# A change to a kernel

A Trainium2 kernel in raw Bass. Each change is traced through the code before it is run; then its result is given, and at the end why.

## The inputs

From the reference program:

~~~python
D_MODEL = 1024
BATCH = 1
SEQ = 512
DEPTH = 2
GRID_W = 64
CTX_LEN = 256
N_MIXERS = 4
GROUP_WIDTH = D_MODEL // N_MIXERS
D_MIX = N_MIXERS * GROUP_WIDTH
HEAD_DIM = 64
BLOCK = 128
ROPE_THETA = 10000.0
EPS = 1e-6
NEG_INF = -1e30
N_MOD = 6
A_HEADS = GROUP_WIDTH // HEAD_DIM
A_KV_HEADS = 2
WINDOW = 128
POOL_SIZES = (2, 4, 8, 16)
POOL_GROUP = GROUP_WIDTH // len(POOL_SIZES)
C_NOPE = 64
C_ROPE = 32
C_V = 64
C_HEADS = GROUP_WIDTH // C_V
C_Q_RANK = D_MODEL // 4
C_KV_RANK = D_MODEL // 8
D_HEADS = GROUP_WIDTH // HEAD_DIM
D_KV_HEADS = 2
D_FF = -(-(8 * D_MODEL) // (3 * 256)) * 256
IN_WIDTHS = (A_HEADS * HEAD_DIM, A_KV_HEADS * HEAD_DIM, A_KV_HEADS * HEAD_DIM,
             GROUP_WIDTH,
             C_Q_RANK, C_KV_RANK, C_ROPE,
             D_HEADS * HEAD_DIM, D_KV_HEADS * HEAD_DIM, D_KV_HEADS * HEAD_DIM)
IN_SPLITS = tuple(int(v) for v in np.cumsum(IN_WIDTHS)[:-1])
IN_WIDTH = int(sum(IN_WIDTHS))
_drawn_inputs = setup_inputs
def setup_inputs(seed: int = 0) -> dict:
    key = jax.random.key(seed)
    ks = jax.random.split(key, 23)
    f32 = jnp.float32
    L, D = DEPTH, D_MODEL
    def nrm(k, shape, scale):
        return jax.random.normal(k, shape, f32) * scale
    def gain(k, shape):
        return 1.0 + 0.02 * jax.random.normal(k, shape, f32)
    return {
        'x': nrm(ks[0], (BATCH, SEQ, D), 1.0),
        'c': nrm(ks[1], (BATCH, D), 1.0),
        'ctx': nrm(ks[2], (BATCH, CTX_LEN, D), 1.0),
        'c_ctx': nrm(ks[3], (D,), 1.0),
        'w_ada': nrm(ks[4], (L, D, N_MOD * D), 0.5 * D ** -0.5),
        'b_ada': nrm(ks[5], (L, N_MOD * D), 0.02),
        'g_pre1': gain(ks[6], (L, D)),
        'g_post1': gain(ks[7], (L, D)),
        'w_in': nrm(ks[8], (L, D, IN_WIDTH), D ** -0.5),
        'a_sink': nrm(ks[9], (L, A_HEADS), 1.0),
        'pool_w': nrm(ks[10], (L, len(POOL_SIZES), POOL_GROUP, POOL_GROUP), POOL_GROUP ** -0.5),
        'pool_scale': gain(ks[11], (L, GROUP_WIDTH)),
        'c_gq': gain(ks[12], (L, C_Q_RANK)),
        'c_wuq': nrm(ks[13], (L, C_Q_RANK, C_HEADS * (C_NOPE + C_ROPE)), C_Q_RANK ** -0.5),
        'c_gkv': gain(ks[14], (L, C_KV_RANK)),
        'c_wukv': nrm(ks[15], (L, C_KV_RANK, C_HEADS * (C_NOPE + C_V)), C_KV_RANK ** -0.5),
        'd_gq': gain(ks[16], (L, HEAD_DIM)),
        'd_gk': gain(ks[17], (L, HEAD_DIM)),
        'w_out': nrm(ks[18], (L, D_MIX, D), D_MIX ** -0.5),
        'g_pre2': gain(ks[19], (L, D)),
        'g_post2': gain(ks[20], (L, D)),
        'w_gu': nrm(ks[21], (L, D, 2 * D_FF), D ** -0.5),
        'w_down': nrm(ks[22], (L, D_FF, D), D_FF ** -0.5),
    }
def setup_inputs(seed=0):
    import zlib
    import numpy as np
    out = dict(_drawn_inputs(seed))
    spreads = {}
    factors = {'g_pre1': 7.058,
     'g_post1': 6.791,
     'a_sink': 8.0,
     'pool_scale': 7.3,
     'c_gq': 8.0,
     'c_gkv': 8.0,
     'd_gq': 8.0,
     'd_gk': 8.0,
     'g_pre2': 5.314,
     'g_post2': 7.2}
    for name, (base, spread) in spreads.items():
        noise = np.random.default_rng([zlib.crc32(name.encode()), seed]).standard_normal(out[name].shape)
        drawn = base * np.exp(spread * noise) if base else spread * noise
        out[name] = jnp.asarray(drawn.astype(out[name].dtype))
    for name, factor in factors.items():
        out[name] = (out[name] * factor).astype(out[name].dtype)
    return out
~~~

## The kernel

This version passes the check below. Parts that the changes do not touch are left out, as marked.

~~~python
from contextlib import ExitStack
import concourse.bass as bass
from concourse import mybir
F32 = mybir.dt.float32
F32R = mybir.dt.float32r
BF16 = mybir.dt.bfloat16
ALU = mybir.AluOpType
ACT = mybir.ActivationFunctionType
AX = mybir.AxisListType
LAYERS = 2
P = 128
D = 1024
DC = D // P
CTX, LAT = 256, 512
TOK = CTX + LAT
NB = TOK // P
CB = CTX // P
FF = 2816
FG = (8, 8, 6)
N_IN, N_OUT = 14, DC
TILES = N_IN + N_OUT + sum(2 * j + DC for j in FG)
(VA, VD, CQ0, CQ1, CKV, KR, QD0, QD1, KD, QA0, QA1, KA, UB0, UB1) = range(N_IN)
EPS = 1e-6
PAD = 8
PW = PAD + CTX + 2 * PAD + LAT + PAD
ADA = 48
ADA_FIRST = DC
ADA_MID = 3 * DC
ADA_G = 4
MID_SLOTS = 3
MID_EARLY = {9: 3, 10: 2}
MID_TILES = (3, 2, 3, 2, 3, 2, 2, 2)
LATE = ADA_FIRST + ADA_MID
NG = 4 * DC
PB_ADA = NG
PPS = PB_ADA + ADA
PGQ, PGKV, PDGQ, PDGK, PSINK = PPS + 2, PPS + 4, PPS + 5, PPS + 6, PPS + 7
NPAR = PSINK + 4
KID, KMEAN = 0, P
KINV = KMEAN + 5
KEDGE = KINV + 2
NCONST = KEDGE + 2 * 4 * PAD
RHD, RC = 0, 2
HEADS = ([("D", 8 + h, 18 + h // 2, 2 + h // 2, 64, 12 + h) for h in range(4)]
         + [("C", 4 + h, 14 + h, 4 + h, 96, 8 + h) for h in range(4)]
         + [("A", h, 12 + h // 2, h // 2, 64, h) for h in range(4)])
NH = len(HEADS)
SCALE = {"A": 64 ** -0.5, "C": 96 ** -0.5, "D": 64 ** -0.5}
KEYS = (0, 2, 3, 4, 5, 1)
AUX = ([("sum", "pre1"), ("bc", "pre1"), ("sum", "cq"), ("bc", "cq"), ("sum", "ckv"), ("bc", "ckv"),
        ("sum", "qd0")] + [("lq", h) for h in range(4)] + [("bc", "qd0"), ("sum", "qd1")]
       + [("lk", h) for h in range(4)] + [("lv", 0), ("lv", 1), ("sum", "kd"), ("bc", "qd1"), ("bc", "kd")])
AUX2 = [("sum", "post1"), ("bc", "post1"), ("sum", "pre2"), ("bc", "pre2")]
AUX3 = [("sum", "post2"), ("bc", "post2")]
NORMS = ["pre1", "cq", "ckv", "qd0", "qd1", "kd", "post1", "pre2", "post2"]
def query_blocks(l):
    return list(range(CB if l == LAYERS - 1 else 0, NB))
def query_range(l, h, kb):
    t0 = CTX if l == LAYERS - 1 else 0
    if kb < CB:
        return t0, TOK
    if HEADS[h][0] != "A":
        return CTX, TOK
    j = kb - CB
    return CTX + P * max(j - 1, 0), CTX + P * min(j + 2, LAT // P)
def key_spans(h, b):
    if b < CB:
        return [(0, 0, CTX, [])]
    if HEADS[h][0] != "A":
        return [(0, 0, 512, []), (512, 512, TOK - 512, [])]
    first, end = max(b - 1, CB), min(b + 2, NB)
    spans = [(0, 0, CTX, [])]
    for j in range(first, end, 2):
        n = min(2, end - j)
        masks = [(CTX + (jj - first) * P, "before" if jj < b else "after") for jj in range(j, j + n) if jj != b]
        spans.append((CTX + (j - first) * P, j * P, n * P, masks))
    return spans
def keys_read(h, b):
    c0, _, n, _ = key_spans(h, b)[-1]
    return c0 + n
def product_order(l):
    qb = query_blocks(l)
    def alternate(keys):
        return [((k[0], l, *k[1:]), 2 + n % 2) for n, k in enumerate(keys)]
    order = alternate(AUX)
    if l == 0:
        order.insert(1, (("ada", l), 1))
    order += [(("tile", l, i), i % 2) for i in range(N_IN)]
    order += [(("max", l, 0, b), 3) for b in qb] + [(("negm", l, 0), 3)]
    for h in range(NH):
        for j in range(len(KEYS)):
            order.append((("s", l, h, j), j % 2))
            if h + 1 < NH and 2 <= j < 5:
                order += [(("max", l, h + 1, b), 3) for b in qb[2 * (j - 2):2 * (j - 1)]]
        if h + 1 < NH:
            order.append((("negm", l, h + 1), 3))
        order.append((("o", l, h), 2))
        if h == 0:
            order += [(("pool", l, c), 3) for c in range(2)]
    order += [(("tile", l, N_IN + m), m % 2) for m in range(N_OUT)] + alternate(AUX2)
    order += [(("tile", l, N_IN + N_OUT + f), f % 4) for f in range(TILES - N_IN - N_OUT)]
    return order + alternate(AUX3)
def psum_plan():
    plan, uses, numbers = {}, [0] * 4, {}
    for l in range(LAYERS):
        for key, slot in product_order(l):
            plan[key] = (slot, uses[slot])
            uses[slot] += 1
            if key[0] not in ("tile", "o"):
                numbers[key] = len(numbers) + 1
    return plan, numbers
PLAN, AUXN = psum_plan()
def build(nc, x_t, cond, cond_t, ada_first, ada_t, stream, params, wuq_t, wukv_t, pool_w, consts, consts_b, rope_t, out_t):
    ctx = ExitStack()
    with ctx:
        def sem(name):
            return ctx.enter_context(nc.semaphore(name))
        used = [nc.sbuf_base + (-nc.sbuf_base) % 32]
        def sb(name, shape, dt=F32, at=None):
            size = 2 if dt == BF16 else 4
            for s in shape[1:]:
                size *= s
            here = used[0] if at is None else at
            if at is None:
                used[0] = here + size + (-size) % 32
            return nc.alloc_sbuf_tensor_at(name, shape, dt, offset=here)
        xT = sb("xT", [P, DC, TOK])
        h_hi = sb("h_hi", [P, DC, TOK], F32R)
        h_lo = sb("h_lo", [P, DC, TOK], F32R)
        w_raw = sb("w_raw", [P, 2, DC, P])
        w_hi = sb("w_hi", [P, 2, DC, P], F32R)
        w_lo = sb("w_lo", [P, 2, DC, P], F32R)
        work = sb("work", [P, 6, PW])
        par = sb("par", [P, LAYERS, NPAR])
        mod = sb("mod", [P, LAYERS * ADA, 2])
        coef = sb("coef", [P, LAYERS, 4, DC, 2])
        kf = sb("kf", [P, NCONST])
        kb16 = sb("kb16", [P, 4, P], BF16)
        negmax = sb("negmax", [P, NB])
        stat = sb("stat", [P, 2, 2 * NB])
        sink8 = sb("sink8", [P, LAYERS, 4])
        adacc = sb("adacc", [P, ADA_G, 2])
        silu_t = sb("silu_t", [P, DC, 2])
        eps = sb("eps", [P, 1])
        tick = sb("tick", [P, 2])
        phase = used[0]
        QK = sb("QK", [P, 20, TOK])
        V = sb("V", [P, NB, 9, P])
        wuq_at = used[0]
        wuq = sb("wuq", [P, 2, 384])
        cast_rows = sb("cast_rows", [P, 2, TOK], BF16, at=wuq_at)
        negm_diag = sb("negm_diag", [P, TOK], BF16)
        rope_at = used[0]
        rope_tab = sb("rope_tab", [P, 4, LAT])
        windows_ab = sb("windows_ab", [P, 2, PW], at=rope_at)
        assert 2 * PW <= 4 * LAT
        wukv = sb("wukv", [P, 512])
        poolw = sb("poolw", [P, 2, P])
        assert used[0] <= nc.sbuf_usable_end, used[0]
        ada_w = sb("ada_w", [P, DC, DC, P], at=phase)
        ada_rows = sb("ada_rows", [P, ADA_FIRST, D], at=phase + 4 * DC * D)
        cond0 = sb("cond0", [P, 2, D], at=phase + 8 * DC * D)
        mid_at = phase + 4 * 4 * TOK
        ada_mid = sb("ada_mid", [P, MID_SLOTS, D], at=mid_at)
        mid_scrap = sb("mid_scrap", [P, D], at=mid_at + 4 * MID_SLOTS * D)
        cond_mid = sb("cond_mid", [P, 2, D], at=mid_at + 4 * (MID_SLOTS + 1) * D)
        assert mid_at + 4 * (MID_SLOTS + 3) * D <= phase + 4 * 12 * TOK
        used[0] = phase
        act_hi = sb("act_hi", [P, FG[0], TOK], F32R)
        act_lo = sb("act_lo", [P, FG[0], TOK], F32R)
        y = sb("y", [P, DC, TOK])
        assert used[0] <= nc.sbuf_usable_end
# ... lines 173 to 175 left out
        silu_rows = nc.dram_tensor("silu_rows", (1, 2, D), F32, kind="Internal").ap()
        ps = [ctx.enter_context(nc.psum_tensor(f"ps{i}", [P, 1024], F32)) for i in range(4)]
# ... lines 178 to 212 left out
        casts, max_done, diag_ready = sem("casts"), sem("max_done"), sem("diag_ready")
        head_done = sem("head_done")
        x_new = sem("x_new")
        prod_step = sem("prod_step")
# ... lines 217 to 220 left out
        def filled(eng, key):
            if key[0] == "tile":
                eng.wait_ge(tile_done, key[1] * TILES + key[2] + 1)
            else:
                eng.wait_ge(aux_done, AUXN[key])
        def read(eng, key):
            slot, use = PLAN[key]
            eng.wait_ge(read_out[slot], use + 1)
        def pt(key):
            return ps[PLAN[key][0]]
        def reads(key):
            return read_out[PLAN[key][0]]
        def nid(l, name):
            return l * len(NORMS) + NORMS.index(name)
        def streams(t0):
            return [(slice(CTX, TOK), 0)] + ([(slice(0, CTX), 1)] if t0 == 0 else [])
        def t0_of(l, name):
            return CTX if l == LAYERS - 1 and name in ("qd0", "qd1", "cq", "post1", "pre2", "post2") else 0
        def heads_in(name):
            return 2 if name in ("qd0", "qd1", "kd") else 1
        def scratch(c):
            return work[:, c, 0:TOK]
        RAW = {"cq": [QK[:, 0, :], QK[:, 1, :]], "ckv": [QK[:, 2, :]],
               "qd0": [QK[:, 9, :]], "qd1": [QK[:, 11, :]], "kd": [QK[:, 19, :]]}
        SQ = {"cq": [0, 1], "ckv": [2], "qd0": [0], "qd1": [1], "kd": [2]}
        MEAN = {"pre1": 0, "post1": 0, "pre2": 0, "post2": 0, "cq": 1, "ckv": 2, "qd0": 3, "qd1": 3, "kd": 3}
        B_ROW = {name: 0 if name == "kd" else 3 for name in NORMS}
        SWAP_ROW = (4, 1)
        def sq_count(l, name, n):
            return (4 * l + ("pre1", "post1", "pre2", "post2").index(name)) * DC + n
        def rope_count(l, n):
            return 2 * (6 * l + n)
        def norm_scaled(l, name, n):
            per = [("pre1", DC), ("cq", 2), ("ckv", 1), ("qd0", 1), ("qd1", 1), ("kd", 1), ("pre2", DC)]
            total = l * sum(k for _, k in per)
            for who, k in per:
                if who == name:
                    return total + n
                total += k
        COEFS = 4 * LAYERS
# ... lines 261 to 274 left out
            def lowrank_weights(l):
                sp.dma_start(wuq[:, :, :], wuq_t[l]).then_inc(lora_in, 16)
                sp.dma_start(wukv[:, :], wukv_t[l]).then_inc(lora_in, 16)
                sp.dma_start(poolw[:, :, :], pool_w[l]).then_inc(lora_in, 16)
                sp.dma_start(rope_tab[:, :, :], rope_t).then_inc(lora_in, 16)
# ... lines 280 to 315 left out
            def link(ins):
                steps[0] += 1
                ins.then_inc(pool_step, 1)
                pool.wait_ge(pool_step, steps[0])
# ... lines 320 to 340 left out
            def add_squares(l, name):
                t0 = t0_of(l, name)
                total = work[:, 2, t0:TOK]
                for c in range(1, DC - 2):
                    pool.wait_ge(sq_ready, sq_count(l, name, c + 1))
                    if c > 1:
                        pool.wait_ge(pool_sum, pool_sums[0])
                    nc.gpsimd.tensor_tensor(total, total, work[:, c % 2, t0:TOK], ALU.add).then_inc(pool_sum, 1)
                    pool_sums[0] += 1
# ... lines 350 to 356 left out
                def splits(first, end):
                    with pool.Fori(first // 2, end // 2) as i:
                        for n in range(2):
                            split(i * 2 + (base + n), n, i * 16 + 16 * (base // 2 + 1), i * 2 + (base + n - 1))
# ... lines 361 to 380 left out
        def _(act):
# ... lines 382 to 384 left out
            def link(ins):
                steps[0] += 1
                ins.then_inc(act_step, 1)
                act.wait_ge(act_step, steps[0])
            def act_square(out, in_):
                nc.scalar.activation(out, in_, ACT.Square).then_inc(sq_ready, 1)
# ... lines 391 to 410 left out
            def scale_y(l, name, which, chunks):
                t0 = t0_of(l, name)
                for c in chunks:
                    for cols, s in streams(t0):
                        nc.scalar.activation(y[:, c, cols], y[:, c, cols], ACT.Copy,
                                             scale=coef[:, l, which, c, s:s + 1]).then_inc(y_scaled, 1)
# ... lines 417 to 435 left out
            def shifts(l, name, which):
                t0 = t0_of(l, name)
                norm = 2 * l + (name == "pre2")
                for c in range(DC):
                    act.wait_ge(scaled, norm_scaled(l, name, c + 1))
                    for cols, s in streams(t0):
                        nc.scalar.activation(h_hi[:, c, cols], work[:, 4 + c % 2, cols], ACT.Identity,
                                             bias=mod[:, l * ADA + which * DC + c, s:s + 1]).then_inc(hi_ready, 1)
            def raw_and_square(l, i, name, c):
                key = ("tile", l, i)
                t0 = t0_of(l, name)
                n = TOK - t0
                filled(act, key)
                nc.scalar.activation(RAW[name][c][:, t0:TOK], pt(key)[:, 0:n], ACT.Copy).then_inc(act_step, 1)
                steps[0] += 1
                nc.scalar.activation(scratch(SQ[name][c])[:, t0:TOK], pt(key)[:, 0:n],
                                     ACT.Square).then_inc(reads(key), 1)
# ... lines 453 to 469 left out
            for l in range(LAYERS):
                last = l == LAYERS - 1
                if l == 0:
                    def x_ready(c):
                        act.wait_ge(x_in[c // 4], 16)
                        if c == 4:
                            act.wait_ge(cond_in, 16)
                            nc.scalar.activation(cond0[:, :, :], cond0[:, :, :], ACT.Silu).then_inc(silu_done, 1)
                            act.wait_ge(silu_done, 2)
                            act.dma_start(silu_rows, cond0[0:1, :, :]).then_inc(silu_saved, 16)
# ... lines 480 to 493 left out
                    act.wait_ge(aux_done, AUXN[("sum", l, "pre1")])
                raw_and_square(l, CQ0, "cq", 0)
                raw_and_square(l, CQ1, "cq", 1)
                raw_and_square(l, CKV, "ckv", 0)
                rms(l, "cq")
                key = ("tile", l, KR)
                filled(act, key)
                nc.scalar.activation(QK[64:96, 14, :], pt(key)[0:32, 0:TOK], ACT.Copy).then_inc(reads(key), 1)
                rms(l, "ckv")
                act.wait_ge(aux_done, AUXN[("sum", l, "cq")])
                raw_and_square(l, QD0, "qd0", 0)
                for h in range(3):
                    act.wait_ge(krope_ready, l + 1)
                    nc.scalar.activation(QK[64:96, 15 + h, :], QK[64:96, 14, :], ACT.Copy).then_inc(krope_spread, 1)
                raw_and_square(l, QD1, "qd1", 0)
                rms(l, "qd0")
                tq = CTX if last else 0
                for h in range(4):
                    key = ("lq", l, h)
                    filled(act, key)
                    nc.scalar.activation(QK[0:96, 4 + h, tq:TOK], pt(key)[0:96, 0:TOK - tq],
                                         ACT.Copy).then_inc(reads(key), 1)
                act.wait_ge(aux_done, AUXN[("sum", l, "ckv")])
                raw_and_square(l, KD, "kd", 0)
                swap_halves(QK[:, 9, :], QK[:, 8, :], QK[:, 9, :], CTX, False,
                            lambda: act.wait_ge(scaled, norm_scaled(l, "qd0", 1)))
                rms(l, "qd1")
                for h in range(4):
                    key = ("lk", l, h)
                    filled(act, key)
                    nc.scalar.activation(QK[0:64, 14 + h, :], pt(key)[0:64, 0:TOK],
                                         ACT.Copy).then_inc(reads(key), 1)
                for c in range(2):
                    key = ("lv", l, c)
                    filled(act, key)
                    b0, b1 = (0, 4) if c == 0 else (4, NB)
                    nc.scalar.activation(
                        V[:, b0:b1, 4:8, 64:P],
                        pt(key)[:, 0:256 * (b1 - b0)].rearrange("p (b h d) -> p b h d", h=4, d=64),
                        ACT.Copy).then_inc(reads(key), 1)
                rms(l, "kd")
                def swap_tile(i, even):
                    key = ("tile", l, i)
                    off = 0 if last and i != KA else CTX
                    if i == QA0:
                        act.wait_ge(aux_done, AUXN[("lv", l, 1)])
                    swap_halves(pt(key), QK[:, even, :], QK[:, even + 1, :], off, off == CTX,
                                lambda: filled(act, key))
                swap_tile(QA0, 0)
                swap_halves(QK[:, 11, :], QK[:, 10, :], QK[:, 11, :], CTX, False,
                            lambda: act.wait_ge(scaled, norm_scaled(l, "qd1", 1)))
                swap_halves(QK[:, 19, :], QK[:, 18, :], QK[:, 19, :], CTX, False,
                            lambda: act.wait_ge(scaled, norm_scaled(l, "kd", 1)))
                swap_tile(QA1, 2)
                swap_tile(KA, 12)
                for c in range(2):
                    key = ("tile", l, UB0 + c)
                    dst = work[:, 3 if c == 0 else 2, :]
                    filled(act, key)
                    if c == 0:
                        act.wait_ge(aux_done, AUXN[("bc", l, "kd")])
                    act.wait_ge(pads, 2 * l + c + 1)
                    if not last:
                        link(nc.scalar.activation(dst[:, PAD:PAD + CTX], pt(key)[:, 0:CTX], ACT.Copy))
                    nc.scalar.activation(dst[:, 3 * PAD + CTX:3 * PAD + TOK], pt(key)[:, CTX - tq:TOK - tq],
                                         ACT.Copy).then_inc(reads(key), 1)
                n_q = TOK - tq
                def negmax_row(h):
                    kind, q, _, _, rows, _ = HEADS[h]
                    key = ("negm", l, h)
                    filled(act, key)
                    ins = nc.scalar.activation(QK[rows:rows + 1, q, tq:TOK], pt(key)[rows:rows + 1, 0:n_q], ACT.Copy)
                    if kind == "A":
                        link(ins)
                        act.wait_ge(head_done, l * NH // 2 + 1)
                        half = slice(64 * (h % 2), 64 * (h % 2) + 64)
                        s = PSINK + h - (NH - 4)
                        ins = nc.scalar.activation(work[half, 2 + h // 2 % 2, 0:n_q], pt(key)[half, 0:n_q], ACT.Exp,
                                                   bias=par[half, l, s:s + 1], scale=SCALE[kind])
                    ins.then_inc(reads(key), 1)
                def mid_load(n):
                    if n < ADA_MID:
                        if n >= MID_SLOTS:
                            act.wait_ge(ada_used, 2 * (ADA_FIRST + n - MID_SLOTS + 1))
                        act.dma_start(ada_mid[:, n % MID_SLOTS, :], ada_t[ADA_FIRST + n]
                                      ).then_inc(ada_mid_in[n % MID_SLOTS], 16)
                negmax_row(0)
                loaded = MID_SLOTS
                for h in range(NH):
                    kind = HEADS[h][0]
                    for j, kb in enumerate(KEYS):
                        u = (l * NH + h) * len(KEYS) + j
                        key = ("s", l, h, j)
                        a, b = query_range(l, h, kb)
                        filled(act, key)
                        if u >= 2:
                            act.wait_ge(pv_done, u - 1)
                        nc.scalar.activation(work[:, j % 2, a:b], pt(key)[:, a - tq:b - tq], ACT.Exp,
                                             scale=SCALE[kind]).then_inc(reads(key), 1)
                    if h + 1 < NH:
                        negmax_row(h + 1)
                    if l == 0 and h == NH - 4:
                        act.dma_start(cond_mid[:, :, :], silu_rows[0].partition_broadcast(P)).then_inc(cond_in, 16)
                        for n in range(MID_SLOTS):
                            mid_load(n)
                    if l == 0 and h - 1 in MID_EARLY:
                        for n in range(MID_EARLY[h - 1]):
                            mid_load(loaded)
                            loaded += 1
                    act.wait_ge(pv_done, (l * NH + h + 1) * len(KEYS))
                    if h and h % 2 == 0:
                        act.wait_ge(head_done, (l * NH + h) // 2)
                    half = slice(64 * (h % 2), 64 * (h % 2) + 64)
                    other = slice(64 - 64 * (h % 2), P - 64 * (h % 2))
                    o = pt(("o", l, h))
                    link(nc.scalar.activation(work[half, 4, 0:n_q], o[half, 0:n_q], ACT.Copy))
                    nc.scalar.activation(work[half, 5, 0:n_q], o[other, 0:n_q], ACT.Copy).then_inc(read_out[2], 1)
                t0 = tq
                act.wait_ge(head_done, (l + 1) * NH // 2)
                if l == 0:
                    act.dma_start(cond1[:, :, :], silu_rows[0].partition_broadcast(P)).then_inc(cond1_in, 16)
                    for m in range(2):
                        act.dma_start(ada1[:, m, :], ada_t[LATE + m]).then_inc(ada1_in[m], 16)
                for c in range(DC):
                    key = ("tile", l, N_IN + c)
                    if l == 0 and c:
                        for n in range(MID_TILES[c - 1]):
                            mid_load(loaded)
                            loaded += 1
                    filled(act, key)
                    if c > 2:
                        act.wait_ge(sum_step, sums[0] + c - 2)
                    dst = work[:, 2, t0:TOK] if c == 0 else work[:, c % 2, t0:TOK]
                    nc.scalar.activation(dst, pt(key)[:, 0:n_q], ACT.Square).then_inc(sq_ready, 1)
                    nc.scalar.activation(y[:, c, t0:TOK], pt(key)[:, 0:n_q], ACT.Copy).then_inc(reads(key), 1)
                sums[0] += DC - 1
                last_sum[0] = AUXN[("sum", l, "post1")]
                read(act, key)
                rms(l, "post1")
                act.wait_ge(coef_ready, 3 if l == 0 else COEFS)
                scale_y(l, "post1", 1, range(DC))
                squares_of(l, "pre2", xT, lambda c: act.wait_ge(x_new, 2 * l * DC + c + 1))
                rms(l, "pre2")
                shifts(l, "pre2", 3)
                def ada_load(first, i, m):
                    act.wait_ge(ada_used, i * (2 * ADA_G) + 2 * (LATE + ADA_G * first + m + 1))
                    act.dma_start(ada1[:, m % 2, :], ada_t[i * ADA_G + (LATE + ADA_G * first + m + 2)]
                                  ).then_inc(ada1_in[m % 2], 16)
                pairs = 0
# ... lines 643 to 676 left out
        def _(dve):
# ... lines 678 to 686 left out
            def link(ins):
                steps[0] += 1
                ins.then_inc(dve_step, 1)
                dve.wait_ge(dve_step, steps[0])
            def add_squares(l, name, ready):
                t0 = t0_of(l, name)
                total = work[:, 2, t0:TOK]
                for c in range(1, DC):
                    ready(c)
                    if c > 1:
                        dve.wait_ge(sum_step, sums[0])
                    nc.vector.tensor_tensor(total, total, work[:, c % 2, t0:TOK], ALU.add).then_inc(sum_step, 1)
                    sums[0] += 1
# ... lines 700 to 710 left out
            def reciprocal(l, name):
                nh = heads_in(name)
                b0 = t0_of(l, name) // P
                read(dve, ("sum", l, name))
                nc.vector.reciprocal(stat[:, 1, b0 * nh:NB * nh],
                                     stat[:, 0, b0 * nh:NB * nh]).then_inc(rstd_ready, 1)
# ... lines 717 to 750 left out
                def product(c):
                    ys[0] += len(streams(t0))
                    dve.wait_ge(y_scaled, ys[0])
                    if c >= 2:
                        dve.wait_ge(x_new, xs[0])
                    nc.vector.tensor_tensor(work[:, 4 + c % 2, t0:TOK], y[:, c, t0:TOK],
                                            pt(key)[:, 0:TOK - t0], ALU.mult).then_inc(dve_step, 1)
                    steps[0] += 1
# ... lines 759 to 769 left out
            def release(key):
                dve.wait_ge(dve_step, steps[0])
                dve.nop().then_inc(reads(key), 1)
# ... lines 773 to 801 left out
            def rope_c(tile):
                x = QK[64:96, tile, CTX:TOK]
                t1, t2 = work[64:96, 5, 0:LAT], work[64:96, 4, 0:LAT]
                link(nc.vector.stream_shuffle(t2, x, list(range(16, 32)) + list(range(16))))
                link(nc.vector.tensor_tensor(t1, x, cos_c, ALU.mult))
                link(nc.vector.tensor_tensor(t2, t2, sin_c, ALU.mult))
                return nc.vector.tensor_tensor(x, t1, t2, ALU.add)
            def add_bias(l, first, end, values=None):
                m = mod[:, l * ADA + first:l * ADA + end, :]
                b = par[:, l, PB_ADA + first:PB_ADA + end].unsqueeze(2).broadcast_to([P, end - first, 2])
                link(nc.vector.tensor_tensor(m, m if values is None else values, b, ALU.add))
# ... lines 813 to 824 left out
            def dot(weights, cond, s, out, after, scrap):
                if after is not None:
                    dve.wait_ge(ada_used, after)
                nc.vector.tensor_tensor_reduce(weights if s else scrap, weights, cond[:, s, :], 1.0, 0.0,
                                               ALU.mult, ALU.add, out).then_inc(ada_used, 1)
# ... lines 830 to 846 left out
            for l in range(LAYERS):
# ... lines 848 to 883 left out
                def cast(h):
                    _, q, k, _, rows, _ = HEADS[h]
                    if h:
                        dve.wait_ge(aux_done, AUXN[("max", l, h - 1, NB - 1)])
                    nc.vector.tensor_copy(cast_q[0:rows, tq:TOK], QK[0:rows, q, tq:TOK]).then_inc(casts, 1)
                    nc.vector.tensor_copy(cast_k[0:rows, :], QK[0:rows, k, :]).then_inc(casts, 1)
                def rope_tile(n, i, even):
                    key = ("tile", l, i)
                    off = 0 if last and i != KA else CTX
                    dve.wait_ge(roped, rope_count(l, n))
                    rope(pt(key), QK[:, even, :], QK[:, even + 1, :], off, off == CTX, key)
# ... lines 895 to 903 left out
                read(dve, ("lk", l, 3))
                dve.wait_ge(krope_spread, 3 * (l + 1))
                cast(0)
                rope_tile(4, QA1, 2)
                rope_tile(5, KA, 12)
                dve.wait_ge(roped, rope_count(l, 6))
                nc.vector.memset(QK[64:65, 19, :], 1.0).then_inc(last_ones, 1)
                for c in range(2):
                    u = work[:, 3 if c == 0 else 2, :]
                    dve.wait_ge(aux_done, AUXN[("bc", l, "kd")])
                    link(nc.vector.memset(u[:, 0:PAD], 0.0))
                    link(nc.vector.memset(u[:, PAD + CTX:3 * PAD + CTX], 0.0))
                    nc.vector.memset(u[:, PW - PAD:PW], 0.0).then_inc(pads, 1)
                def mid_dots(chunks):
                    for n in range(mids[0], mids[0] + chunks):
                        dve.wait_ge(ada_mid_in[n % MID_SLOTS], 16 * (n // MID_SLOTS + 1))
                        for s in range(2):
                            dot(ada_mid[:, n % MID_SLOTS, :], cond_mid, s, mod[:, 2 * DC + n, s:s + 1],
                                2 * (ADA_FIRST + n) + s, mid_scrap[:, :])
                    mids[0] += chunks
                def maxima(h, between=()):
                    kind = HEADS[h][0]
                    between = iter(between)
                    if l or h:
                        dve.wait_ge(diag_ready, l * NH + h)
                    for b in query_blocks(l):
                        key = ("max", l, h, b)
                        filled(dve, key)
                        nc.vector.tensor_reduce(negmax[:, b:b + 1], pt(key)[:, 0:keys_read(h, b)], AX.X, ALU.max,
                                                negate=True).then_inc(reads(key), 1)
                        next(between, None)
                    for _ in between:
                        pass
                    read(dve, key)
                    b0 = tq // P
                    if kind == "A":
                        s = h - (NH - 4)
                        link(nc.vector.tensor_scalar(negmax[:, b0:NB], negmax[:, b0:NB], sink8[:, l, s:s + 1], None,
                                                     ALU.min))
                    if h:
                        filled(dve, ("negm", l, h - 1))
                    nc.vector.tensor_tensor(
                        negm_diag[:, tq:TOK].rearrange("p (b c) -> p b c", c=P),
                        id16.unsqueeze(1).broadcast_to([P, NB - b0, P]),
                        negmax[:, b0:NB].unsqueeze(2).broadcast_to([P, NB - b0, P]), ALU.mult).then_inc(diag_ready, 1)
                def finish(h):
                    kind, _, _, _, _, chunk = HEADS[h]
                    read(dve, ("o", l, h))
                    o, den = work[:, 4, 0:n_q], work[:, 5, 0:n_q]
                    if kind == "A":
                        link(nc.vector.tensor_tensor(den, den, work[:, 2 + h // 2 % 2, 0:n_q], ALU.add))
                    link(nc.vector.reciprocal(den, den))
                    yield
                    link(nc.vector.tensor_tensor(o, o, den, ALU.mult))
                    yield
                    hi = h_hi[:, chunk // 2, tq:TOK]
                    link(nc.vector.tensor_copy(hi, o))
                    yield
                    nc.vector.tensor_tensor(h_lo[:, chunk // 2, tq:TOK], o, hi.bitcast(F32),
                                            ALU.subtract).then_inc(head_done, 1)
                    dve.wait_ge(head_done, (l * NH + h + 1) // 2)
                maxima(0)
                cast(1)
                for h in range(NH):
                    pair = finish(h - 1) if h and h % 2 == 0 else iter(())
                    next(pair, None)
                    if h + 1 < NH:
                        maxima(h + 1, pair)
                    if h + 2 < NH:
                        cast(h + 2)
                    if l == 0 and h in MID_EARLY:
                        if not mids[0]:
                            dve.wait_ge(cond_in, 32)
                        mid_dots(MID_EARLY[h])
                    if h == 0:
                        for c in range(2):
                            u = work[:, 3 if c == 0 else 2, :]
                            dve.wait_ge(pooled, 2 * l + c + 1)
                            s = windows_ab[:, 1, :]
                            for e, at in enumerate((PAD, CTX, 3 * PAD + CTX, 2 * PAD + TOK)):
                                k = KEDGE + (c * 4 + e) * PAD
                                link(nc.vector.tensor_tensor(s[:, at:at + PAD], s[:, at:at + PAD], kf[:, k:k + PAD], ALU.mult))
                            ins = nc.vector.scalar_tensor_tensor(
                                out=u[:, PAD:PW - PAD], in0=s[:, PAD:PW - PAD], scalar=kf[:, KINV + c:KINV + c + 1],
                                in1=u[:, PAD:PW - PAD], op0=ALU.mult, op1=ALU.subtract)
                            ins.then_inc(ypool_f, 1)
                        for c in range(2):
                            key = ("pool", l, c)
                            filled(dve, key)
                            f = work[:, 3, 0:n_q]
                            link(nc.vector.tensor_scalar(f, pt(key)[:, 0:n_q], par[:, l, PPS + c:PPS + c + 1], None,
                                                         ALU.mult))
                            dve.nop().then_inc(reads(key), 1)
                            link(nc.vector.tensor_copy(h_hi[:, 2 + c, tq:TOK], f))
                            link(nc.vector.tensor_tensor(h_lo[:, 2 + c, tq:TOK], f,
                                                         h_hi[:, 2 + c, tq:TOK].bitcast(F32), ALU.subtract))
                for _ in finish(NH - 1):
                    pass
                def square_ready(c):
                    if l == 0:
                        if c == 1:
                            mid_dots(MID_TILES[0])
                        mid_dots(MID_TILES[c])
                    dve.wait_ge(sq_ready, sq_count(l, "post1", c + 1))
                add_squares(l, "post1", square_ready)
                if l == 0:
                    dve.wait_ge(ada_used, 2 * LATE)
                    add_bias(0, 2 * DC, 2 * DC + ADA_MID)
                    coefficients(0, [1, 2])
                reciprocal(l, "post1")
                residual(l, "post1")
                add_last_squares(l, "pre2")
                reciprocal(l, "pre2")
                modulate(l, "pre2", 3)
                release(("bc", l, "pre2"))
                pairs = 0
                f0 = N_IN + N_OUT
                groups = 0
                def ada_group(first, i):
                    if first == 0:
                        dve.wait_ge(cond1_in, 16)
                    for m in range(ADA_G):
                        dve.wait_ge(ada1_in[m % 2], i * 32 + (32 * first + 16 * (m // 2) + 16))
                        for s in range(2):
                            dot(ada1[:, m % 2, :], cond1, s, adacc[:, m, s:s + 1],
                                i * (2 * ADA_G) + (2 * (LATE + ADA_G * first + m) + s), scrap)
                    dve.wait_ge(ada_used, i * (2 * ADA_G) + 2 * (LATE + ADA_G * (first + 1)))
                    dst = mod[:, bass.ds(i * ADA_G + (DC + LATE + first * ADA_G), ADA_G), :]
                    nc.vector.tensor_copy(dst, adacc[:, :, :]).then_inc(ada_copied, 1)
                    dve.wait_ge(ada_copied, i + (first + 1))
                for g, ng in enumerate(FG):
                    with dve.Fori(0, ng // 2) as i:
                        if l == 0:
                            ada_group(groups, i)
                        for e in range(2):
                            dve.wait_ge(tile_done, i * 4 + (l * TILES + f0 + 2 * e + 2))
                            dve.wait_ge(read_out[2 * e], i + (PLAN[("tile", l, f0 + 2 * e)][1] + 1))
                            prod = work[:, 2 + e, tq:TOK]
                            nc.vector.tensor_tensor(prod, work[:, e, tq:TOK], ps[2 * e + 1][:, 0:n_q],
                                                    ALU.mult).then_inc(read_out[2 * e + 1], 1)
                            dve.wait_ge(read_out[2 * e + 1], i + (PLAN[("tile", l, f0 + 2 * e + 1)][1] + 1))
                            at = bass.ds(i * 2 + e, 1)
                            nc.vector.tensor_copy(act_hi[:, at, tq:TOK], prod.unsqueeze(1)).then_inc(act_hi_made, 1)
                            dve.nop().then_inc(silu_free, 1)
                            dve.wait_ge(act_hi_made, i * 2 + (l * sum(FG) + pairs + e + 1))
                            nc.vector.tensor_tensor(act_lo[:, at, tq:TOK], prod.unsqueeze(1),
                                                    act_hi[:, at, tq:TOK].bitcast(F32),
                                                    ALU.subtract).then_inc(prod_step, 1)
                            dve.wait_ge(prod_step, i * 2 + (l * sum(FG) + pairs + e + 1))
                    pairs += ng
                    groups += ng // 2
                    f0 += 2 * ng
                    if g == 0:
                        if l == 0:
                            with dve.Fori(0, DC // 4) as i:
                                ada_group(groups, i)
                        groups += DC // 4
                    if g:
                        for m in range(4):
                            dve.wait_ge(read_out[m], PLAN[("tile", l, f0 - 2 * ng - 4 + m)][1] + 1)
                        if g == 1:
# ... lines 1065 to 1087 left out
        def _(pe):
            uses = [0] * 4
            los = [0]
            def claim(key):
                slot, use = PLAN[key]
                if use:
                    pe.wait_ge(read_out[slot], use)
                return ps[slot]
            def pieces(a, b, t0):
                a -= t0
                b -= t0
                cuts = [a] + [512] * (a < 512 < b) + [b]
                return [(slice(p, q), slice(p + t0, q + t0)) for p, q in zip(cuts, cuts[1:])]
            def passes(dst, slot, k, tokens, width, hi, lo, kk, first, end):
                for p, (w, h) in enumerate(((w_hi, hi), (w_hi, lo), (w_lo, hi))):
                    for cols, toks in tokens:
                        mm = pe.matmul(dst[0:width, cols], w[:, slot, k, 0:width], h[:, kk, toks],
                                       start=first and p == 0, stop=end and p == 2)
                return mm
# ... lines 1107 to 1144 left out
            def spread(l, name):
                key = ("bc", l, name)
                dst = claim(key)
                pe.wait_ge(bcast_ready, nid(l, name) + 1)
                b0 = t0_of(l, name) // P
                for b in range(b0, NB):
                    mm = pe.matmul(dst[:, (b - b0) * P:(b - b0 + 1) * P], work[:, B_ROW[name], b * P:(b + 1) * P], ident,
                                   start=True, stop=True)
                mm.then_inc(aux_done, 1)
# ... lines 1154 to 1165 left out
            def stream_sums(l, name):
                norm_sums[0] += 2 if name in ("pre1", "pre2") else DC - 1
                pe.wait_ge(sum_step, norm_sums[0])
                sums(l, name, [2])
                if (l, name) == (0, "pre1"):
                    first_scale(DC // 2, DC)
                spread(l, name)
            for l in range(LAYERS):
# ... lines 1174 to 1181 left out
                def h_chunk(k):
                    pe.wait_ge(lo_ready, lo0 + 2 * (k + 1))
# ... lines 1184 to 1233 left out
                def maxima(h, blocks):
# ... lines 1235 to 1237 left out
                    for b in blocks:
                        key = ("max", l, h, b)
                        dst = claim(key)
                        if b == query_blocks(l)[0]:
                            pe.wait_ge(casts, 2 * (l * NH + h + 1))
                        q = cast_rows[0:rows, 0, b * P:(b + 1) * P]
                        spans = key_spans(h, b)
                        for s, (c0, k0, n, mask) in enumerate(spans):
                            mm = pe.matmul(dst[:, c0:c0 + n], q, cast_rows[0:rows, 1, k0:k0 + n],
                                           start=True, stop=not mask, skip_group_check=True)
                            for m0, side in mask:
                                mm = pe.matmul(dst[:, m0:m0 + P], id16, upper16 if side == "before" else lower16, start=False, stop=True,
                                               skip_group_check=True)
                        mm.then_inc(aux_done, 1)
                def spread_negmax(h):
                    key = ("negm", l, h)
                    dst = claim(key)
                    pe.wait_ge(diag_ready, l * NH + h + 1)
                    for cols, toks in pieces(tq, TOK, tq):
                        mm = pe.matmul(dst[:, cols], ones16, negm_diag[:, toks], start=True, stop=True)
                    mm.then_inc(aux_done, 1)
                def scores(h, j):
                    kind, q, k, _, rows, _ = HEADS[h]
                    kb = KEYS[j]
                    dst = claim(("s", l, h, j))
                    if j == 0:
                        read(pe, ("negm", l, h))
                    a, b = query_range(l, h, kb)
                    masks = []
                    if kind == "A" and kb >= CB:
                        masks = [(t, m) for t, m in (((kb - 1) * P, upper16), ((kb + 1) * P, lower16))
                                 if a <= t < b and t != kb * P and t >= CTX]
                    for cols, toks in pieces(a, b, tq):
                        inside = [(t, m) for t, m in masks if toks.start <= t < toks.stop]
                        mm = pe.matmul(dst[:, cols], QK[0:rows + 1, k, kb * P:(kb + 1) * P],
                                       QK[0:rows + 1, q, toks], start=True, stop=not inside,
                                       skip_group_check=True)
                        for n, (t, m) in enumerate(inside):
                            mm = pe.matmul(dst[:, t - tq:t - tq + P], id16, m, start=False,
                                           stop=(n == len(inside) - 1), skip_group_check=True)
                    mm.then_inc(aux_done, 1)
                def values(h, j):
                    _, _, _, v, _, _ = HEADS[h]
                    kb = KEYS[j]
                    if j == 0:
                        claim(("o", l, h))
                    dst = ps[PLAN[("o", l, h)][0]]
                    read(pe, ("s", l, h, j))
                    a, b = query_range(l, h, kb)
                    first = v * P + (64 if h % 2 == 0 else 0)
                    lhs = V[:, kb, :, :].rearrange("p v e -> p (v e)")[:, first:first + P]
                    for cols, toks in pieces(a, b, tq):
                        mm = pe.matmul(dst[:, cols], lhs, work[:, j % 2, toks], start=(j == 0),
                                       stop=(j == len(KEYS) - 1), skip_group_check=True)
                    mm.then_inc(pv_done, 1)
                blocks = query_blocks(l)
                def first_maxima(k):
                    pe.wait_ge(krope_spread, 3 * (l + 1))
                    maxima(0, blocks[k:k + 1])
                project(l, UB0, tq)
                project(l, UB1, tq, ready=first_maxima)
                spread_negmax(0)
                pe.wait_ge(v_ones, 4 * (l + 1))
                pe.wait_ge(last_ones, l + 1)
                for h in range(NH):
                    for j in range(len(KEYS)):
                        scores(h, j)
                        ahead = blocks[2 * (j - 2):2 * (j - 1)] if h + 1 < NH and 2 <= j < 5 else []
                        maxima(h + 1, ahead[:1])
                        if j and j < len(KEYS) - 1:
                            values(h, j - 1)
                        maxima(h + 1, ahead[1:])
                    values(h, len(KEYS) - 2)
                    if h + 1 < NH:
                        spread_negmax(h + 1)
                    values(h, len(KEYS) - 1)
                    if h == 0:
                        for c in range(2):
                            key = ("pool", l, c)
                            dst = claim(key)
                            pe.wait_ge(ypool_f, 2 * l + c + 1)
                            u = work[:, 3 if c == 0 else 2, :]
                            if tq:
                                runs = [(slice(0, LAT), 3 * PAD + CTX)]
                            else:
                                runs = [(slice(0, CTX), PAD), (slice(CTX, 512), 3 * PAD + CTX),
                                        (slice(512, TOK), 3 * PAD + 512)]
                            for cols, at in runs:
                                mm = pe.matmul(dst[:, cols], poolw[:, c, :], u[:, at:at + cols.stop - cols.start],
                                               start=True, stop=True)
                            mm.then_inc(aux_done, 1)
                pe.wait_ge(split_done, l * TILES + N_IN + 2)
                dsts = [claim(("tile", l, N_IN + m)) for m in range(2)]
                order = [2, 3, 4, 5, 6, 7, 0, 1]
                for n, k in enumerate(order):
                    pe.wait_ge(head_done, l * NH // 2 + (NH // 2 - 1 + k if k < 2 else NH // 2 - 2))
                    for m in range(2):
                        mm = passes(dsts[m], m, k, pieces(tq, TOK, tq), P, h_hi, h_lo, k, n == 0, n == DC - 1)
                        if n == DC - 1:
                            mm.then_inc(tile_done, 1)
                for m in range(2, N_OUT):
                    project(l, N_IN + m, tq)
                read(pe, ("tile", l, N_IN + N_OUT - 1))
                stream_sums(l, "post1")
                stream_sums(l, "pre2")
                n_s = 1 if last else 2
                los[0] += n_s * DC
                tokens = pieces(tq, TOK, tq)
                f0 = N_IN + N_OUT
                pairs = 0
                for g, ng in enumerate(FG):
                    first = 0
                    if g == 0:
                        first = 1
                        pe.wait_ge(split_done, l * TILES + f0 + 2)
                        dsts = [claim(("tile", l, f0 + m)) for m in range(2)]
                        for k in range(DC):
                            pe.wait_ge(lo_ready, los[0] - n_s * (DC - k - 1))
                            for m in range(2):
                                mm = passes(dsts[m], m, k, tokens, P, h_hi, h_lo, k, k == 0, k == DC - 1)
                                if k == DC - 1:
                                    mm.then_inc(tile_done, 1)
                        for m in range(2, 4):
                            project(l, f0 + m, tq)
                    with pe.Fori(first, ng // 2) as i:
                        for m in range(4):
                            use = PLAN[("tile", l, f0 + m)][1]
                            pe.wait_ge(read_out[m], i + use)
                            pe.wait_ge(split_done, i * 4 + (l * TILES + f0 + m + 1))
                            for k in range(DC):
                                mm = passes(ps[m], m % 2, k, tokens, P, h_hi, h_lo, k, k == 0, k == DC - 1)
                            mm.then_inc(tile_done, 1)
                    f0 += 2 * ng
                    pairs += ng
                    with pe.Fori(0, DC // 4) as i:
                        for m in range(4):
                            use = PLAN[("tile", l, f0 + m)][1]
                            pe.wait_ge(read_out[m], i + use)
                            pe.wait_ge(split_done, i * 4 + (l * TILES + f0 + m + 1))
                            for k in range(ng):
                                if m == 0:
                                    pe.wait_ge(prod_step, l * sum(FG) + pairs - (ng - k - 1))
                                mm = passes(ps[m], m % 2, k, tokens, P, act_hi, act_lo, k, k == 0, k == ng - 1)
                            mm.then_inc(tile_done, 1)
                    f0 += DC
                stream_sums(l, "post2")
def constants(np, bf16):
    k = np.zeros((P, NCONST), np.float32)
    k[:, KID:KID + P] = np.eye(P)
    k[:, KMEAN] = 1 / D
    k[:, KMEAN + 1] = 1 / 256
# ... lines 1389 to 1418 left out
def layout(np, bf16, v):
    L = LAYERS
    def tiles(w):
        l, kk, n = w.shape
        w = w.reshape(l, kk // P, P, n // P, P).transpose(0, 3, 2, 1, 4)
        if kk // P < DC:
            w = np.concatenate([w, np.zeros(w.shape[:3] + (DC - kk // P, P), w.dtype)], axis=3)
        return w
# ... lines 1427 to 1439 left out
    def columns(a):
        return a.reshape(L, -1, P).transpose(2, 0, 1)
    def twice(a):
        return columns(np.concatenate([a, a], axis=1))
# ... lines 1444 to 1464 left out
def kernel(**inputs):
# ... lines 1466 to 1472 left out
    args = [nc.dram_tensor(n, a.shape, mybir.dt.from_np(a.dtype), kind="ExternalInput").ap()
            for n, a in arrays.items()]
    args.append(nc.dram_tensor("out_t", (P, DC, LAT), F32, kind="ExternalOutput").ap())
# ... lines 1476 to 1480 left out
~~~

## The check

Each version is built for the chip and then run in the instruction-level simulator with its race detector on. The run must end, and the outputs must be finite and agree with the reference within bounds. A version can fail by a data race, a semaphore race, a deadlock, NaN or inf, wrong values, a read of memory that it has not written, or a refusal by the build. The simulator fills memory that was never written with NaN and refuses most reads of bytes that still belong to an earlier tile.

## Change 1, to the kernel above

~~~diff
--- before.py
+++ after.py
@@ -95,7 +95,7 @@
         if h + 1 < NH:
             order.append((("negm", l, h + 1), 3))
         order.append((("o", l, h), 2))
-        if h == 0:
+        if h == 1:
             order += [(("pool", l, c), 3) for c in range(2)]
     order += [(("tile", l, N_IN + m), m % 2) for m in range(N_OUT)] + alternate(AUX2)
     order += [(("tile", l, N_IN + N_OUT + f), f % 4) for f in range(TILES - N_IN - N_OUT)]
@@ -565,7 +565,7 @@
                     ins = nc.scalar.activation(QK[rows:rows + 1, q, tq:TOK], pt(key)[rows:rows + 1, 0:n_q], ACT.Copy)
                     if kind == "A":
                         link(ins)
-                        act.wait_ge(head_done, l * NH // 2 + 1)
+                        act.wait_ge(head_done, l * NH // 2 + 2)
                         half = slice(64 * (h % 2), 64 * (h % 2) + 64)
                         s = PSINK + h - (NH - 4)
                         ins = nc.scalar.activation(work[half, 2 + h // 2 % 2, 0:n_q], pt(key)[half, 0:n_q], ACT.Exp,
@@ -975,8 +975,8 @@
                         if not mids[0]:
                             dve.wait_ge(cond_in, 32)
                         mid_dots(MID_EARLY[h])
-                    if h == 0:
-                        for c in range(2):
+                    if h < 2:
+                        for c in (h,):
                             u = work[:, 3 if c == 0 else 2, :]
                             dve.wait_ge(pooled, 2 * l + c + 1)
                             s = windows_ab[:, 1, :]
@@ -987,6 +987,7 @@
                                 out=u[:, PAD:PW - PAD], in0=s[:, PAD:PW - PAD], scalar=kf[:, KINV + c:KINV + c + 1],
                                 in1=u[:, PAD:PW - PAD], op0=ALU.mult, op1=ALU.subtract)
                             ins.then_inc(ypool_f, 1)
+                    if h == 1:
                         for c in range(2):
                             key = ("pool", l, c)
                             filled(dve, key)
@@ -1311,7 +1312,7 @@
                     if h + 1 < NH:
                         spread_negmax(h + 1)
                     values(h, len(KEYS) - 1)
-                    if h == 0:
+                    if h == 1:
                         for c in range(2):
                             key = ("pool", l, c)
                             dst = claim(key)
~~~

### Trace

1. The hunks, in order.
 - `product_order`: `("pool", l, 0..1)` on slot 3 moves from after `("o", l, 0)` to after `("o", l, 1)`. This renumbers `PLAN` uses of `ps[3]` and `AUXN`.
 - `negmax_row`, A heads: the `head_done` wait rises from `l*NH//2 + 1` to `+ 2`, ahead of the sink Exp into `work` row 2 or 3.
 - DVE loop: the edge fix-up and `scalar_tensor_tensor` (`windows_ab`, `u`, `ypool_f`) run c=0 at h=0 and c=1 at h=1.
 - DVE loop: the pool-product reads (`work[:,3]`, `h_hi`/`h_lo` chunks 2, 3) run at h=1.
 - PE loop: the pool matmuls run after `values(1, 5)`.

2. Does the numbering match what PE issues? For h=1 the plan is s(1,0..5) with max(2,b) between, then negm(2), o(1), pool 0, pool 1, then the h=2 keys. PE issues scores and `maxima(2, ...)`, `spread_negmax(2)`, `values(1,5)`, pool 0, pool 1. "o" carries no `AUXN` number, so the `aux_done` increments follow the plan. At h=0 the pool keys vanish from both lists. They agree.

3. Slot 3 hand-over. The pool 0 claim waits for `read_out[3]` to cover negm(2), which ACT releases in `negmax_row(2)`. Pool 1 waits on DVE's `nop` after the linked read of pool 0; the link waits for completion, so the nop is not an early signal. Max(3, first block) waits on pool 1's nop. Each increment from ACT or DVE is followed by a PE claim before the next user, so the two engines' increments on one semaphore cannot be exchanged. `read(pe, negm(2))` in `scores(2,0)` is already met.

4. Can this cycle? DVE at h=1 runs `maxima(2)`, `cast(3)`, c=1 edges, then waits for pool 0. PE reaches pool 0 after negm(2), needing `diag_ready` l*12+3 from `maxima(2)`, already past on DVE; and after `values(1,5)`, needing ACT's Exp for s(1,5). That Exp waits only on `pv_done` u-1, an earlier PE product. `negmax_row(2)` follows on ACT. `ypool_f` 2l+1 came at h=0 and 2l+2 comes before DVE's wait. ACT then copies o(1) with no `head_done` wait at odd h. At h=2 ACT wants `head_done` l*6+1 from `finish(1)`, which DVE interleaves in `maxima(3)`; PE supplies max(3) using s(2,j) and `values`, before ACT's end-of-head wait. The chain runs out.

5. Does GpSimd's window work stall or overwrite? `windows` is left out. Both groups use `windows_ab[:, 1, :]`, and DVE still handles c=0 then c=1 with the same `pooled` and `ypool_f` counts: 1, 2 for l=0; 3, 4 for l=1. A GpSimd wait on c=0's increment is met at h=0, as before. The delay of c=1 only lengthens how long its data lies there; no printed DVE, PE or ACT line of h=0 or h=1 writes `windows_ab`.

6. Do `u` rows survive longer? Row 3 (c=0) and row 2 (c=1) now live until the end of head 1. During heads 0 and 1 ACT's Exps write rows 0 and 1, and the o copies rows 4 and 5. `finish(1)` starts at h=2 on rows 4 and 5. Sink Exps start with head 8. None of these touches rows 2 or 3 in heads 0 and 1.
 - `f = work[:, 3, 0:n_q]` overwrites group 0's `u` only after `filled(pool 0)`, which follows PE's read; pool 1 reads row 2. The second `f` follows linked reads of the first.

7. Is the sink write still ordered? Head 8 writes row 2, head 10 row 3. `head_done` l*6+2 comes from `finish(3)` at DVE h=4, after the h=1 pool block with its waits on both pool products. ACT asks during h=7, having already passed l*6+3 at h=6. This closes both the overwrite and any hang.

8. Output operands. PE's w_out pass starts at k=2 with `head_done` l*6+4, from `finish(7)`. DVE's pool splits into chunks 2 and 3 are linked, so complete before `finish(1)`. Older readers of those chunks, the UB1 projection passes, finished before `pads`/`pooled` could lead to `ypool_f`.

9. `poolw` lifetime. The call that reloads it for layer 1 sits in omitted lines. The same call fills `wuq`, whose bytes hold `cast_rows`; these are used until max(11), long after h=1. Layer 1, n_q = 512: `runs` covers 0..512, matching `f`.

10. Operand kinds are unchanged: DVE takes one PSUM input per pool read. The riskiest access is the later `u` read against row 3's reuse by `f`, closed by `filled(dve, key)`, and against the sinks by the raised `head_done` wait. No fault is found; the forecast is a pass, with residual doubt in the unseen window and reload lines.

Verdict before the run: it passes the check (chance of passing: 92 in 100).

### Result

The version passed the check.

## Why change 1 passed

A near version deadlocked:

~~~text
DeadlockException: Deadlock detected!
simulate(): machine quiescent with 7 timeline(s) still parked — deadlock:
  Core 0: PE waits for ACT, ACT waits for PE.
  The program has branches, so an instruction said to be still to come may never run.
  Core 0: PE is stuck at I-5848 (EventSemaphore, just before kernel.py:1327): read_out3 (Sem135) is 32 and must be >= 33. ACT I-841 (Activation, kernel.py:565) would add 1, but comes 12 instructions after I-823, where ACT is stuck; 157 more instructions would add to it.
[cut]
~~~

From that version to this one:

~~~diff
--- before.py
+++ after.py
@@ -988,5 +988,5 @@
                                 in1=u[:, PAD:PW - PAD], op0=ALU.mult, op1=ALU.subtract)
                             ins.then_inc(ypool_f, 1)
-                    if h == 2:
+                    if h == 1:
                         for c in range(2):
                             key = ("pool", l, c)
~~~

The risk was slot 3's hand-over between PE and DVE. PE runs both pool products at h=1, with `claim(key)` before each. Slot 3 has 11 uses from `AUX`, then 6 maxima and one negm for each of heads 0, 1 and 2: 11 + 3·7 = 32. In layer 0, pool 0 therefore waits for `read_out[3]` at 32 and pool 1 at 33. Only DVE's `dve.nop().then_inc(reads(key), 1)` after reading pool 0 gives the 33rd. The added `if h == 1:` puts that read after `maxima(2)` and before `maxima(3)`.

The near version held the read back to h == 2, behind `maxima(3, pair)`. That call waits with `filled(dve, key)` for max(3, 0), which PE issues only after pool 1: a cycle. The message fits: PE stuck with "read_out3 (Sem135) is 32 and must be >= 33". It names ACT I-841, a later incrementer (likely `negmax_row(3)`), and says ACT waits for PE, likely for head 2's scores. The missing DVE nop is not named in the printed part, so DVE's share in the cycle is read from the code; the repair, which moves only DVE's read of the pool products, bears it out.

The rule comes from the code: a slot's reader must not stand behind a wait for products that PE issues after its next claim of that slot.

On a chip. No chip run of this version is shown, and a pass in the simulator leaves that open.

The trace in hindsight. The forecast was right. Steps 3 and 4 decided it: pool 1 waits on the nop after pool 0's read, and DVE at h=1 reaches that read with only `maxima(2)`, `cast(3)` and the c=1 edge work ahead of it. Step 4 has one false detail: "waits only on `pv_done` u-1"; the Exp also has `filled(act, key)`, which PE's earlier `scores` meets, so the conclusion stands. Step 5 is also wrong that no printed DVE line of h=0 or h=1 writes `windows_ab`: the edge products write `s`, which is `windows_ab[:, 1, :]`. They are each group's own in-place fix-up, after its `pooled` wait, so this does no harm. Step 5's claim that a GpSimd wait "is met at h=0" rested on the left-out `windows`, and step 9 on the unseen reload of `poolw`; the pass settles both for this run in the simulator. The other counts recompute correctly, including `head_done` l*6+1 at h=2 and l*6+4 for the w_out pass.

To carry over. When a product in a shared PSUM slot moves to another loop trip, move its plan entry, its PE issue and its reader together, and count the slot's semaphore. Check that the reader is not behind a wait for products that PE issues after its next claim of that slot.
